# A change to a kernel

A Trainium2 kernel in raw Bass. Each change is traced through the code before it is run; then its result is given, and at the end why.

## The inputs

From the reference program:

~~~python
D_MODEL = 1024
BATCH = 1
SEQ = 2048
DEPTH = 2
DEC_BATCH = 8
DEC_SEQ = 1
PAST_LEN = 2048
PAGE_SIZE = 128
N_A = DEPTH // 2
N_B = DEPTH - N_A
N_HEADS = 16
HEAD_DIM = 64
N_KV = 2
GROUP = N_HEADS // N_KV
D_MAIN = N_HEADS * HEAD_DIM
D_RNN = D_MAIN
N_BLOCKS = 16
BLOCK_W = D_RNN // N_BLOCKS
CONV_W = 4
LRU_C = 8.0
WINDOW = 128
ROPE_THETA = 10000.0
N_MEM = 256
MEM_HEADS = 4
MEM_HD = 128
D_MEMW = MEM_HEADS * MEM_HD
D_IN = 2 * D_MAIN + 2 * D_MEMW
D_CAT = D_MAIN + D_MEMW
EPS = 1e-6
NEG = -1e30
kernel_name = "hawk_yoco_swa_sink_memxattn_step"
_drawn_inputs = setup_inputs
def setup_inputs(seed: int = 0) -> dict:
    key = jax.random.key(seed)
    ks = jax.random.split(key, 25)
    nrm = jax.random.normal
    a0 = jax.random.uniform(ks[20], (N_A, D_RNN), minval=0.9, maxval=0.999)
    return {
        'x_prompt': nrm(ks[0], (BATCH, SEQ, D_MODEL), jnp.float32),
        'x_sample': nrm(ks[1], (DEC_BATCH, DEC_SEQ, D_MODEL), jnp.float32),
        'cache_mem_k': nrm(ks[2], (DEPTH, DEC_BATCH, N_MEM, MEM_HEADS, MEM_HD), jnp.float32),
        'cache_mem_v': nrm(ks[3], (DEPTH, DEC_BATCH, N_MEM, MEM_HEADS, MEM_HD), jnp.float32),
        'state_lru_h': 0.5 * nrm(ks[4], (N_A, DEC_BATCH, D_RNN), jnp.float32),
        'state_conv': nrm(ks[5], (N_A, DEC_BATCH, CONV_W - 1, D_RNN), jnp.float32),
        'cache_win_k': nrm(ks[6], (DEC_BATCH, WINDOW, N_KV, HEAD_DIM), jnp.float32),
        'cache_win_v': nrm(ks[7], (DEC_BATCH, WINDOW, N_KV, HEAD_DIM), jnp.float32),
        'mem_prompt': nrm(ks[8], (BATCH, N_MEM, D_MODEL), jnp.float32),
        'norm_g': 1.0 + 0.05 * nrm(ks[9], (DEPTH, D_MODEL), jnp.float32),
        'w_in': nrm(ks[10], (DEPTH, D_MODEL, D_IN), jnp.float32) * D_MODEL ** -0.5,
        'w_out': nrm(ks[11], (DEPTH, D_CAT, D_MODEL), jnp.float32) * D_CAT ** -0.5,
        'mem_norm_g': 1.0 + 0.05 * nrm(ks[12], (DEPTH, D_MODEL), jnp.float32),
        'w_mem_kv': nrm(ks[13], (DEPTH, D_MODEL, 2 * D_MEMW), jnp.float32) * D_MODEL ** -0.5,
        'conv_w': nrm(ks[14], (N_A, CONV_W, D_RNN), jnp.float32) * CONV_W ** -0.5,
        'conv_b': 0.02 * nrm(ks[15], (N_A, D_RNN), jnp.float32),
        'lru_wa': nrm(ks[16], (N_A, N_BLOCKS, BLOCK_W, BLOCK_W), jnp.float32) * BLOCK_W ** -0.5,
        'lru_ba': 0.1 * nrm(ks[17], (N_A, D_RNN), jnp.float32),
        'lru_wx': nrm(ks[18], (N_A, N_BLOCKS, BLOCK_W, BLOCK_W), jnp.float32) * BLOCK_W ** -0.5,
        'lru_bx': 0.1 * nrm(ks[19], (N_A, D_RNN), jnp.float32),
        'lru_lambda': jnp.log(a0) - jnp.log1p(-a0),
        'kv_norm_g': 1.0 + 0.05 * nrm(ks[21], (D_MODEL,), jnp.float32),
        'w_kv': nrm(ks[22], (D_MODEL, 2 * N_KV * HEAD_DIM), jnp.float32) * D_MODEL ** -0.5,
        'sinks': 0.5 * nrm(ks[23], (N_B, N_HEADS), jnp.float32),
        'final_g': 1.0 + 0.05 * nrm(ks[24], (D_MODEL,), jnp.float32),
    }
def setup_inputs(seed=0):
    import zlib
    import numpy as np
    out = dict(_drawn_inputs(seed))
    spreads = {}
    factors = {}
    for name, (base, spread) in spreads.items():
        noise = np.random.default_rng([zlib.crc32(name.encode()), seed]).standard_normal(out[name].shape)
        drawn = base * np.exp(spread * noise) if base else spread * noise
        out[name] = __import__('jax').numpy.asarray(drawn.astype(out[name].dtype))
    for name, factor in factors.items():
        out[name] = (out[name] * factor).astype(out[name].dtype)
    return out
~~~

## The kernel

This version passes the check below. Parts that the changes do not touch are left out, as marked.

~~~python
import numpy as np
import concourse.bass as bass
from concourse import mybir
from contextlib import ExitStack
F32 = mybir.dt.float32
F32R = mybir.dt.float32r
ALU = mybir.AluOpType
ACT = mybir.ActivationFunctionType
AX_X = mybir.AxisListType.X
D = 1024
KT = D // 128
T = 2048
TT = T // 128
NS = 8
TA = T + NS
CH = 512
NCH = T // CH
# ... lines 18 to 22 left out
M = 256
# ... lines 24 to 33 left out
class Chain:
    def __init__(self, eng, sem, base=0):
        self.eng, self.sem, self.base, self.n = eng, sem, base, 0
    def link(self, ins):
        ins.then_inc(self.sem, 1)
        self.n += 1
        self.eng.wait_ge(self.sem, self.base + self.n)
class Mem:
    def __init__(self, nc, ctx):
# ... lines 43 to 45 left out
        self.HI = base
        self.WS = self.HI + KT * T * 4
        self.LO = self.WS + 8 * KT * 128 * 4
        self.WK = self.LO + KT * T * 4
# ... lines 50 to 75 left out
        q = KT * CH * 4
        self.hi = [self.at(f"x_hi{c}", [128, KT, CH], self.HI + q * c, F32R) for c in range(NCH)]
        self.lo = [self.at(f"x_lo{c}", [128, KT, CH], self.LO + q * c, F32R) for c in range(NCH)]
        self.HI3, self.LO3 = self.HI + 3 * q, self.LO + 3 * q
        self.hn = [self.at(f"hn{c}", [128, KT, CH], p) for c, p in enumerate((self.V0, self.V0 + q, self.HI3, self.LO3))]
        s = KT * 256 * 4
        self.w_raw = [self.at(f"w_raw{p}", [128, KT, 256], self.WS + 2 * s * p) for p in range(2)]
        self.w_lo = [self.at(f"w_lo{p}", [128, KT, 256], self.WS + 2 * s * p, F32R) for p in range(2)]
        self.w_hi = [self.at(f"w_hi{p}", [128, KT, 256], self.WS + 2 * s * p + s, F32R) for p in range(2)]
        z = NI * 128 * 4
        self.z_raw = [self.at(f"z_raw{p}", [128, NI, 128], self.WS + 2 * s * p) for p in range(2)]
        self.z_lo = [self.at(f"z_lo{p}", [128, NI, 128], self.WS + 2 * s * p, F32R) for p in range(2)]
        self.z_hi = [self.at(f"z_hi{p}", [128, NI, 128], self.WS + 2 * s * p + z, F32R) for p in range(2)]
        self.z_x = [self.at(f"z_x{p}", [128, D], self.WS + 2 * s * p + 2 * z) for p in range(2)]
        self.wo_hi = self.at("wo_hi", [128, NI, D], self.HI, F32R)
        self.wo_raw = self.at("wo_raw", [128, NI, D], self.LO)
        self.wo_lo = self.at("wo_lo", [128, NI, D], self.LO, F32R)
        self.psum = ctx.enter_context(nc.psum_tensor("bank", [128, 8, 512], F32))
        self.bank = [self.psum[:, i, :] for i in range(8)]
        self.z_d = nc.dram_tensor("z_scratch", (NI, 128, T), F32).ap()
        self.x1_d = nc.dram_tensor("x1_scratch", (TA, D), F32).ap()
        self.srow_d = nc.dram_tensor("srow_scratch", (2 * NS, 2 * CAT + 256), F32).ap()
        self.kmt_d = nc.dram_tensor("kmt_scratch", (128, NMH * M), F32).ap()
    @staticmethod
    def size(shape):
        return -(-int(np.prod(shape[1:])) * 4 // 32) * 32
    def at(self, name, shape, off, dt=F32):
        size = int(np.prod(shape[1:])) * 4
        assert off + size <= 229344, (name, off + size)
        return self.nc.alloc_sbuf_tensor_at(name, shape, dt, offset=off)
def bc(ap, n):
    return ap.unsqueeze(ap.ndim).broadcast_to(list(ap.shape) + [n])
def scale_weights(nc, m, g, p, gain):
    return nc.gpsimd.tensor_tensor(m.w_raw[p][:, :, :], m.w_raw[p][:, :, :], bc(gain, 256), ALU.mult)
# ... lines 110 to 121 stand in the diff
    xm = m.at("mm_x", [128, 2, D], V0 + 20512)
    raw = m.at("mm_raw", [128, KT, M], m.LO3)
    hh = [m.at("mm_hh0", [128, KT, M], m.HI3, F32R), m.at("mm_hh1", [128, KT, M], V0 + 20512, F32R)]
    hl = [m.at("mm_hl0", [128, KT, M], m.HI3 + 8192, F32R), m.at("mm_hl1", [128, KT, M], V0 + 28704, F32R)]
    nat = m.at("mk_nat", [128, 2, 256], V0 + 36896)
    kst = [m.at(f"mk_st{i}", [128, 2, 256], V0 + 49184 + 2048 * i) for i in range(2)]
    kmt, vm = m.at("kmt0", [128, NMH, M], V0 + 40992), m.at("vm0", [128, 2, DMEM], V0 + 45088)
    rows = m.at("rows", [NR, D], V0 + 45088)
    sp = m.at("sp", [128, 6, KT], V0 + 53280)
    pp = m.bank[0].rearrange("p (k r) -> p k r", k=KT)
    st = m.stat
    n_of = lambda t: 128 if t < TT else NS
    srcs = [(R_CW, 4, A["conv_w"][0]), (R_CB, 1, A["conv_b"]), (R_BA, 1, A["lru_ba"]), (R_BX, 1, A["lru_bx"]),
            (R_LAM, 1, A["lru_lambda"]), (R_G, 2, A["norm_g"]), (R_KVG, 1, A["kv_norm_g"].unsqueeze(0)),
            (R_MG, 2, A["mem_norm_g"]), (R_ST, 24, A["state_conv"][0].rearrange("b k d -> (b k) d")),
            (R_H0, 8, A["state_lru_h"][0])]
# ... lines 138 to 153 stand in the diff
            if not is_k(i):
                s.dma_start(memory_out(outs["mem_v"], l, pair), vm[:, :, 256 * pair:256 * pair + 256] if l == 0 else kst[pair][:, :, :]).then_inc(mk_st, 16)
                return
            if l == 1:
                s.dma_start(m.kmt_d[:, 512 * pair:512 * pair + 512], kst[pair][:, :, :].rearrange("p h c -> p (h c)")).then_inc(mk_kt[pair], 16)
            s.wait_ge(mk_na, nth_k(i) + 1)
            s.dma_start(memory_out(outs["mem_k"], l, pair), nat[:, :, :]).then_inc(mk_nst, 16)
        s.dma_start(xm[:, :, :], A["mem_prompt"][0].rearrange("(t p) d -> p t d", p=128)).then_inc(mm_ld, 16)
        for r, n, src in srcs:
            s.dma_start(rows[r:r + n, :], src).then_inc(ld, 16)
# ... lines 164 to 175 stand in the diff
                    s.dma_start(m.sink_col[b * NH:(b + 1) * NH, :], A["sinks"].rearrange("a h -> h a")).then_inc(ld, 16)
            if i >= 2:
                store(i - 2)
    def sync_end(s):
        for i in (NMK - 2, NMK - 1):
            store_v(s, i)
    def store_v(s, i):
        s.wait_ge(mk_ev, i + 1)
        s.dma_start(memory_out(outs["mem_v"], 1, i % 2), kst[i % 2][:, :, :]).then_inc(mk_st, 16)
    def pool(g):
        g.memset(m.ident[:, :], 0.0).then_inc(ids, 1)
        g.memset(m.pick[:, :], 0.0).then_inc(ids, 1)
        g.memset(m.eps, EPS).then_inc(ids, 1)
        g.memset(m.tmask[:, :, :], 0.0).then_inc(ids, 1)
        g.memset(m.neg, NEG).then_inc(ids, 1)
        g.wait_ge(ids, 5)
        g.affine_select(out=m.ident[:, :], in_=m.ident[:, :], compare_op=ALU.not_equal, fill=1.0,
                        base=0, pattern=[[-1, 128]], channel_multiplier=1).then_inc(ids, 1)
        g.affine_select(out=m.pick[:, :], in_=m.pick[:, :], compare_op=ALU.is_ge, fill=1.0,
                        base=0, pattern=[[-1, 128]], channel_multiplier=1).then_inc(ids, 1)
        g.affine_select(out=m.tmask[:, 0, :], in_=m.tmask[:, 0, :], compare_op=ALU.is_ge, fill=1.0,
                        base=0, pattern=[[1, 128]], channel_multiplier=-1).then_inc(ids, 1)
        g.affine_select(out=m.tmask[:, 1, :], in_=m.tmask[:, 1, :], compare_op=ALU.is_gt, fill=1.0,
# ... lines 199 to 213 stand in the diff
            if t >= 12:
                act.wait_ge(x_tr, t - 1)
            elif t >= 2:
                act.wait_ge(x_ss, t - 1)
            nc.scalar.activation((junk if t < 12 else y)[t % 2][0:n, :], xin[t % 3][0:n, :], ACT.Square,
                                 accum_out=st[0:n, t % 4:t % 4 + 1]).then_inc(x_ss, 1)
        def roots(t, n):
            act.wait_ge(x_ss, t + n)
            r = n_of(t)
            nc.scalar.activation(st[0:r, 4 + t % 4:4 + t % 4 + n], st[0:r, t % 4:t % 4 + n], ACT.Sqrt, bias=m.eps[0:r, :], scale=1.0 / D).then_inc(x_rt, n)
        def high(t):
            n = n_of(t)
            act.wait_ge(x_tr, t + 1)
            for h in range(2):
                src = m.bank[4 + 2 * (t % 2) + h].rearrange("p (k c) -> p k c", k=4)[:, :, 0:n]
                dst = (m.hi[t // 4][:, 4 * h:4 * h + 4, t % 4 * 128:(t % 4 + 1) * 128] if t < TT else m.xs[:, 4 * h:4 * h + 4, 0:NS])
                nc.scalar.activation(dst, src, ACT.Copy).then_inc(x_hi, 1)
        def natural(i):
            act.wait_ge(mk_nt, nth_k(i) + 1)
            if nth_k(i):
                act.wait_ge(mk_nst, 16 * nth_k(i))
            nc.scalar.activation(nat[:, :, :], m.bank[2 + nth_k(i) % 2].rearrange("p (t c) -> p t c", t=2), ACT.Copy).then_inc(mk_na, 1)
        act.wait_ge(mm_ld, 16)
        for t in range(2):
            nc.scalar.activation(junk[t][:, :], xm[:, t, :], ACT.Square, accum_out=st[:, 12 + t:13 + t]).then_inc(mm_ss, 1)
            act.wait_ge(mm_ss, t + 1)
        act.wait_ge(ids, 5)
        nc.scalar.activation(st[:, 14:16], st[:, 12:14], ACT.Sqrt, bias=m.eps, scale=1.0 / D).then_inc(mm_ss, 1)
        weights_hi(0)
        act.wait_ge(mm_tr, 1)
        for b in range(4):
            i = nc.scalar.activation(raw[:, 2 * b:2 * b + 2, :], m.bank[4 + b].rearrange("p (k c) -> p k c", k=2), ACT.Copy)
# ... lines 246 to 249 left out
        for i in range(NMK):
# ... lines 251 to 253 left out
            if i + 1 < NMK:
# ... lines 255 to 268 left out
    def vector(v, c):
# ... lines 270 to 277 left out
        def memory_lo(l):
            for k in range(KT):
                v.wait_ge(mm_hh, l * KT + k + 1)
                nc.vector.scalar_tensor_tensor(hl[l][:, k, :], raw[:, k, :], m.prm[:, k, R_MG + l:R_MG + l + 1],
# ... lines 282 to 291 left out
        def low(t):
            n = n_of(t)
            for h in range(2):
# ... lines 295 to 298 left out
                dst, hi = ((m.lo[t // 4][:, e, at], m.hi[t // 4][:, e, at]) if t < TT else (m.xs[:, e, NS:2 * NS], m.xs[:, e, 0:NS]))
                i = nc.vector.tensor_tensor(dst, src, hi.bitcast(F32), ALU.subtract)
            i.then_inc(x_lo, 1)
        def memory_evac(i):
            l, pair = i // 4, i % 2
            v.wait_ge(mk_done, i + 1)
            if l == 1 and not is_k(i):
                v.wait_ge(mk_kt[pair], 16)
# ... lines 307 to 310 left out
        for i in range(NMK):
# ... lines 312 to 322 left out
        memory_evac(NMK - 1)
# ... lines 324 to 330 left out
        nc.vector.tensor_tensor(sp[:, 0, :], lam, sp[:, 2, :], ALU.min).then_inc(soft, 1)
        v.wait_ge(exp_r, 1)
        c.link(nc.vector.tensor_scalar(sp[:, 3, :], sp[:, 1, :], 2.0, None, ALU.add))
        c.link(nc.vector.reciprocal(sp[:, 3, :], sp[:, 3, :]))
        c.link(nc.vector.tensor_tensor(sp[:, 3, :], sp[:, 3, :], sp[:, 1, :], ALU.mult))
        c.link(nc.vector.tensor_tensor(sp[:, 4, :], sp[:, 3, :], sp[:, 3, :], ALU.mult))
        c.link(nc.vector.tensor_scalar(sp[:, 5, :], sp[:, 4, :], 1.0 / 15, 1.0 / 13, ALU.mult, ALU.add))
        for q in (11, 9, 7, 5, 3, 1):
            c.link(nc.vector.tensor_tensor(sp[:, 5, :], sp[:, 5, :], sp[:, 4, :], ALU.mult))
            c.link(nc.vector.tensor_scalar(sp[:, 5, :], sp[:, 5, :], 1.0 / q, None, ALU.add))
        c.link(nc.vector.tensor_tensor(sp[:, 5, :], sp[:, 5, :], sp[:, 3, :], ALU.mult))
        c.link(nc.vector.tensor_scalar(sp[:, 2, :], sp[:, 2, :], 0.0, None, ALU.max))
        c.link(nc.vector.scalar_tensor_tensor(sp[:, 5, :], sp[:, 5, :], 2.0, sp[:, 2, :], ALU.mult, ALU.add))
        nc.vector.tensor_scalar(m.dvp[:, :, 0], sp[:, 5, :], -4.0, None, ALU.mult)
        nc.vector.tensor_scalar(m.dvp[:, :, 1], sp[:, 5, :], 4.0, None, ALU.mult)
        nc.vector.tensor_scalar(m.dvp[:, :, 2], m.prm[:, :, R_BA], 0.5, None, ALU.mult)
        c.link(nc.vector.tensor_scalar(m.dvp[:, :, 3], m.prm[:, :, R_BX], 0.5, None, ALU.mult))
        return c.base + c.n
    def tensor(pe):
        def flip(t):
            n = n_of(t)
            pe.wait_ge(x_y, t + 1)
            if t >= 2:
                pe.wait_ge(x_lo, t - 1)
            else:
                pe.wait_ge(mm_raw, 1)
            for k in range(KT):
                last = nc.tensor.transpose(m.bank[4 + 2 * (t % 2) + k // 4][:, (k % 4) * 128:(k % 4) * 128 + n],
# ... lines 359 to 365 stand in the diff
            for h in range(2):
                for k in range(KT):
# ... lines 368 to 378 stand in the diff
        def natural(i):
            pe.wait_ge(mk_ev, i + 1)
            if nth_k(i) >= 2:
                pe.wait_ge(mk_na, nth_k(i) - 1)
            kt = kmt[:, 2 * (i % 2):2 * (i % 2) + 2, :] if i < 4 else kst[i % 2][:, :, :]
            for mt in range(2):
                for h in range(2):
                    last = nc.tensor.transpose(m.bank[2 + nth_k(i) % 2][:, 256 * mt + 128 * h:256 * mt + 128 * h + 128],
                                               kt[:, h, mt * 128:(mt + 1) * 128], m.ident[:, :])
            last.then_inc(mk_nt, 1)
        pe.wait_ge(ids, 6)
        pe.wait_ge(ld, 16 * len(srcs))
        for k in range(KT):
            last = nc.tensor.transpose(pp[:, k, 0:NR], rows[:, k * 128:(k + 1) * 128], m.ident[0:NR, 0:NR])
        last.then_inc(pr_tr, 1)
        for t in range(2):
            pe.wait_ge(mm_x, t + 1)
            for k in range(KT):
                last = nc.tensor.transpose(m.bank[4 + k // 2][:, (k % 2) * 256 + 128 * t:(k % 2) * 256 + 128 * t + 128],
                                           xm[:, t, k * 128:(k + 1) * 128], m.ident[:, :])
        last.then_inc(mm_tr, 1)
        pe.wait_ge(prm, 1)
        memory(0)
        for i in range(NMK):
            flip(2 * i)
            flip(2 * i + 1)
            if i + 1 < NMK:
                memory(i + 1)
# ... lines 407 to 409 left out
    return dict(sync=sync, sync_end=sync_end, pool=pool, scalar=scalar, vector=vector, softplus=softplus, tensor=tensor,
                x_ss=x_ss, x_rt=x_rt, x_y=x_y, x_tr=x_tr, mk_hi=mk_hi, mk_lo=mk_lo, mk_nt=mk_nt, mk_na=mk_na, soft=soft, prm=prm, ld=ld, x_lo=x_lo, mk_done=mk_done, mk_ev=mk_ev, mk_st=mk_st, mk_nst=mk_nst, mk_kt=mk_kt,
                kmt=kmt, vm=vm, n_ld=len(srcs) + 1 + NS)
def items(nc, m, sem, l, A, st, prior=None):
    P = f"it{l}_"
    names = ("w_sc w_hi w_lo b_done g_done b_free g_free kv_ld s_done m_ready e_done p_ready t_done pta_ready "
             "ptv_ready o_done z_ready gz_free n_done n_free zeros").split()
    names += ("ach uc_ready ri_done q2_ready sq_ready a_ready" if l == 0 else
              "cs_ld q_ready d_ready es_done x_cur kc_ld k_ready v_tr v_ready wk_t wk_r wk_out").split()
    B = {n: 0 for n in names}
    if l == 0:
        S = {n: sem(P + n) for n in names}
        loaded, row_stored = ([sem(f"{P}{n}{p}") for p in range(2)] for n in ("w_loaded", "row_stored"))
        stored = [sem(f"{P}stored{p}") for p in range(4)]
    else:
        S = {n: prior["S"][n] if n in prior["S"] else st[n] if n in st else sem(P + n) for n in names}
        loaded, row_stored, stored = prior["loaded"], prior["row_stored"], prior["stored"]
        B.update({n: NCH * NI for n in ("b_done", "g_done", "b_free", "g_free", "z_ready", "gz_free")},
                 **{n: NI for n in ("w_sc", "w_hi", "w_lo", "n_done", "n_free")},
# ... lines 429 to 433 left out
    after = lambda n, count: (S[n], B[n] + count)
    bd_ld = [sem(P + f"bd_ld{p}") for p in range(2)] if l == 0 else None
# ... lines 436 to 439 left out
    gth, gh = buf("gth", [128, CH], 0), buf("gh", [128, CH], 2048)
    gz = [buf(f"gz{i}", [128, CH], 4096 + 2048 * i) for i in range(NG)]
    if l == 0:
        u_sb, uc = buf("u_sb", [128, 3 + T], 8192), buf("uc", [128, CH], 16416)
        thr, thi, tt_, m1, a2, q2 = (buf(n, [128, CH], 18464 + 2048 * k) for k, n in enumerate(("thr", "thi", "tt", "m1", "a2", "q2")))
        aa, hh = ([buf(f"{n}{i}", [128, CH], o + 2048 * i) for i in range(2)] for n, o in (("aa", 30752), ("hh", 34848)))
        bd = [[buf(f"bd{p}{g}", [128, 128], 38944 + 1024 * p + 512 * g) for g in range(2)] for p in range(2)]
        kmt, vm = st["kmt"], st["vm"]
        qT, PTm, Pm = buf("qT", [128, CH], 24608), buf("PTm", [128, 2, CH], 26656), buf("Pm", [128, 4, M], 34848)
        vh = [buf(f"vh{i}", [128, 2, 128], 32800 + 1024 * i) for i in range(2)]
    else:
        kT, kV = buf("kT", [128, (TT + 1) * 128], 12288), buf("kV", [128, TT + 1, 128], 12288 + (TT + 1) * 512)
        qT, vh = buf("qT", [128, CH], 29696), [buf(f"vh{i}", [128, 2, 128], 31744 + 1024 * i) for i in range(2)]
        Pm, PTm = buf("Pm", [128, 4, M], 33792), buf("PTm", [128, 2, CH], 37888)
        kmt, vm = buf("kmt", [128, NMH, M], 41984), buf("vm", [128, 2, DMEM], 46080)
        kraw, krot, kcs, vT, wk = buf("kraw", [128, CH], 33792), buf("krot", [128, CH], 35840), buf("kcs", [128, 2, CH], 37888), gh, buf("wk", [128, 128], 35840)
        qraw, cs, qf = buf("qraw", [128, CH], 29696), buf("cs", [128, 2, CH], 44032), [buf(f"qf{i}", [128, CH], 48128 + 2048 * i) for i in range(2)]
        X, PTs = buf("X", [128, 8, W], 39936), buf("PTs", [128, 2, 2, CH], 31744)
# ... lines 458 to 463 left out
    NW = NI + l
# ... lines 465 to 472 left out
    def before(i, p, c, n=1):
# ... lines 474 to 477 left out
    def load_w(s, w):
        s.dma_start(m.w_raw[w % 2][:, :, :], A["w_items"][l][w]).then_inc(loaded[w % 2], 16)
    def load_bd(s, i, p):
        for g, w in enumerate(("lru_wa", "lru_wx")):
# ... lines 482 to 488 left out
    def weights_low(g, w):
        g.wait_ge(S["w_hi"], B["w_hi"] + w + 1)
        g.tensor_tensor(m.w_lo[w % 2][:, :, :], m.w_raw[w % 2][:, :, :], m.w_hi[w % 2][:, :, :].bitcast(F32),
                        ALU.subtract).then_inc(S["w_lo"], 1)
    def weights_act(act, w):
        act.wait_ge(S["w_sc"], B["w_sc"] + w + 1)
        nc.scalar.activation(m.w_hi[w % 2][:, :, :], m.w_raw[w % 2][:, :, :], ACT.Copy).then_inc(S["w_hi"], 1)
    def project(pe, kind, i, p, b, c, ready=None):
        ps, w = (PB, PG)[b], item(kind, i, p)
        if b == 0 and c == 0:
            pe.wait_ge(S["w_lo"], B["w_lo"] + w + 1)
        pe.wait_ge(*after("b_free" if b == 0 else "g_free", proj(kind, i, p, c) + 1))
        for k in range(KT):
            if ready and b == 0:
                ready(pe, c, k)
            a, al = (x[w % 2][:, k, 128 * b:128 * b + 128] for x in (m.w_hi, m.w_lo))
            x, xl = m.hi[c][:, k, :], m.lo[c][:, k, :]
            for q, (s_, r_) in enumerate(((a, x), (a, xl), (al, x))):
                last = nc.tensor.matmul(ps, s_, r_, start=(k == 0 and q == 0), stop=(k == KT - 1 and q == 2))
        last.then_inc(S["b_done" if b == 0 else "g_done"], 1)
    def project_samples(pe, kind, i, p):
# ... lines 510 to 513 left out
        for k in range(KT):
            for t in (m.w_hi, m.w_lo):
                last = nc.tensor.matmul(ps[0:2 * NS, 0:256], m.xs[:, k, :], t[w % 2][:, k, :],
                                        start=(k == 0 and t is m.w_hi), stop=(k == KT - 1 and t is m.w_lo))
        last.then_inc(S["n_done"], 1)
    def evac_samples(act, kind, i, p):
# ... lines 520 to 523 left out
        nc.scalar.activation(row[w % 2][:, :], row_bank[kind][0:2 * NS, 0:256], ACT.Copy).then_inc(S["n_free"], 1)
# ... lines 525 to 528 left out
    def evac_gate(act, kind, i, p, c):
        act.wait_ge(S["g_done"], B["g_done"] + proj(kind, i, p, c) + 1)
        act.wait_ge(S["gz_free"], B["gz_free"] + chunk(kind, i, p, c) + 1)
        nc.scalar.activation(gh[:, :], PG, ACT.Copy, scale=0.5)
        nc.scalar.activation(gth[:, :], PG, ACT.Tanh, scale=0.5).then_inc(S["g_free"], 1)
    def evac_branch(act, kind, i, p, c, dst, scale=1.0):
        act.wait_ge(S["b_done"], B["b_done"] + proj(kind, i, p, c) + 1)
        nc.scalar.activation(dst, PB, ACT.Copy, scale=scale).then_inc(S["b_free"], 1)
# ... lines 537 to 546 left out
    def store_z(s, kind, i, p, c):
        g = chunk(kind, i, p, c)
        s.wait_ge(S["z_ready"], B["z_ready"] + g + 1)
        s.dma_start(m.z_d[item(kind, i, p) - l, :, c * CH:(c + 1) * CH], gz[g % NG][:, :]).then_inc(stored[g % NG], 16)
# ... lines 551 to 579 left out
    def mem_flip_act(act, i, p, c):
        act.wait_ge(S["t_done"], B["t_done"] + chunk("mem", i, p, c) + 1)
        nc.scalar.activation(PTm[:, 0, :], T0, ACT.Copy).then_inc(S["pta_ready"], 1)
# ... lines 583 to 585 left out
    def mem_max(v, chn, i, p, c):
        v.wait_ge(S["s_done"], B["s_done"] + chunk("mem", i, p, c) + 1)
        for b in range(2):
            r = nc.vector.reduce_max(mx[:, 2 * b:2 * b + 2], (S0, S1)[b].rearrange("p (t k) -> p t k", t=2), AX_X)
        chn.link(r)
        nc.vector.tensor_scalar(negm[:, 0:4], mx[:, 0:4], -MEM_SCALE, None, ALU.mult).then_inc(S["m_ready"], 1)
    def mem_norm(v, chn, i, p, c):
        v.wait_ge(S["e_done"], B["e_done"] + 4 * (chunk("mem", i, p, c) + 1))
        chn.link(nc.vector.reciprocal(rinv[:, 0:4], rs[:, 0:4]))
        for t in range(4):
            r = nc.vector.tensor_scalar(Pm[:, t, :], Pm[:, t, :], rinv[:, t:t + 1], None, ALU.mult)
        r.then_inc(S["p_ready"], 1)
    def mem_result(v, i, p, c):
        v.wait_ge(S["o_done"], B["o_done"] + chunk("mem", i, p, c) + 1)
        gate_result(v, "mem", i, p, c, S2)
    MEM = [(j // 8, j // 4 % 2, j % 4) for j in range(G)]
    def mem_pe(pe, ready=None, between=None):
        for q, (i, p, c) in enumerate(MEM):
            project(pe, "mem", i, p, 0, c, ready if q < NCH else None)
            if q == 0 and between:
                between(pe)
            project(pe, "mem", i, p, 1, c)
            if q:
                mem_flip(pe, *MEM[q - 1])
            mem_scores(pe, i, p, c)
            if q:
                mem_values(pe, *MEM[q - 1])
            if c == NCH - 1:
                project_samples(pe, "mem", i, p)
    def mem_act(act, between=None):
        for q, (i, p, c) in enumerate(MEM):
            if q:
                if q == 1 and l == 1:
                    act.wait_ge(S["wk_out"], B["wk_out"] + 32)
                mem_exp(act, *MEM[q - 1])
            evac_branch(act, "mem", i, p, c, qT[:, :])
            if q == 0 and between:
                between(act)
            evac_gate(act, "mem", i, p, c)
            if q:
                mem_flip_act(act, *MEM[q - 1])
            if c == 1:
                weights_act(act, item("mem", i, p) + 1)
            if c == NCH - 1:
                evac_samples(act, "mem", i, p)
    def mem_head(v, chn, q):
        mem_max(v, chn, *MEM[q])
        if q:
            mem_result(v, *MEM[q - 1])
        gate_product(v, "mem", *MEM[q])
        mem_norm(v, chn, *MEM[q])
        mem_flip_dve(v, *MEM[q])
    def mem_dve(v, chn):
        for q, (i, p, c) in enumerate(MEM):
            if c == 0:
                if q == 0:
                    v.wait_ge(*((st["mk_ev"], 8) if l == 0 else after("kv_ld", 32)))
                nc.vector.tensor_copy(vh[p][:, :, :], vm[:, :, (2 * i + p) * 128:(2 * i + p + 1) * 128])
            if q:
                mem_head(v, chn, q - 1)
    def mem_sp(s):
        for q, (i, p, c) in enumerate(MEM):
            if c == 0:
                w = item("mem", i, p)
                if w >= 1:
                    s.wait_ge(S["n_done"], B["n_done"] + w)
                    load_w(s, w + 1)
# ... lines 653 to 657 left out
    def lru_pe(pe):
        for q, (i, p, c) in enumerate(LRU):
# ... lines 660 to 675 left out
    def lru_act(act, ahead):
        par = m.lru_par
        chn = Chain(act, S["ach"])
        for q, (i, p, c) in enumerate(LRU):
# ... lines 680 to 684 left out
            evac_branch(act, "main", i, p, c, u_sb[:, 3 + c * CH:3 + (c + 1) * CH])
            if c == 0:
                chn.link(nc.scalar.activation(par[:, :], m.dvp[:, 2 * i + p, :], ACT.Copy))
# ... lines 688 to 703 left out
    def lru_scan(v, chn, q):
# ... lines 705 to 707 left out
        init = 0.0 if c == 0 else hh[(c + 1) % 2][:, CH - 1:CH]
# ... lines 709 to 711 left out
        if c == NCH - 1:
            nc.vector.tensor_copy(m.out_t[:, 2 * i + p, 0:1], hh[c % 2][:, CH - 1:CH])
    def lru_dve(v, chn, ahead):
        for q, (i, p, c) in enumerate(LRU):
# ... lines 716 to 721 left out
            u = lambda k: u_sb[:, c * CH + k:c * CH + k + CH]
# ... lines 723 to 739 left out
    def lru_sp(s, ahead):
        for q, (i, p, c) in enumerate(LRU):
            if c == 0:
                w = item("main", i, p)
                if w + 1 < NW:
                    s.wait_ge(S["n_done"], B["n_done"] + w)
                    load_w(s, w + 1)
# ... lines 747 to 781 left out
    def kv_act(act, behind):
        for c in range(NCH):
# ... lines 784 to 789 left out
            nc.scalar.activation(vT[:, :], PG, ACT.Copy).then_inc(S["g_free"], 1)
# ... lines 791 to 796 left out
    def kv_values(act, c):
        act.wait_ge(S["v_tr"], B["v_tr"] + c + 1)
        nc.scalar.activation(kV[:, 4 * c + 1:4 * c + 5, :], T0.rearrange("p (t e) -> p t e", t=4), ACT.Copy).then_inc(S["v_ready"], 1)
    def kv_end_act(act):
        kv_values(act, NCH - 1)
        act.wait_ge(S["wk_t"], B["wk_t"] + 1)
        nc.scalar.activation(wk[:, :], T1[:, 0:128], ACT.Copy).then_inc(S["wk_r"], 1)
    def kv_dve(v, chn):
        for c in range(NCH):
# ... lines 806 to 810 left out
            nc.vector.tensor_tensor(kT[:, 128 + c * CH:128 + (c + 1) * CH], kraw[:, :], krot[:, :], ALU.add).then_inc(S["k_ready"], 1)
    def kv_sp(s, outs):
        for c in range(NCH):
            if c:
                s.wait_ge(S["k_ready"], B["k_ready"] + c)
            s.dma_start(kcs[:, :, :], A["rope"][:, :, c * CH:(c + 1) * CH]).then_inc(S["kc_ld"], 16)
        store_samples(s, "kv", 0, 0)
        s.wait_ge(S["wk_r"], B["wk_r"] + 1)
        s.dma_start(outs["wk_p"][0].rearrange("w g d -> w (g d)"), wk[:, :]).then_inc(S["wk_out"], 16)
        s.dma_start(outs["wv_p"][0].rearrange("w g d -> w (g d)"), kV[:, TT, :]).then_inc(S["wk_out"], 16)
# ... lines 821 to 849 left out
    def swa_values(pe, q):
        c = q % NCH
        pe.wait_ge(S["ptv_ready"], B["ptv_ready"] + G + q + 1)
        for t in range(4):
            for kt in range(2):
                for h in range(2):
                    last = nc.tensor.matmul(T0[64 * h:64 * h + 64, t * 128:(t + 1) * 128], kV[:, 4 * c + t + kt, 64 * h:64 * h + 64],
                                            PTs[:, h, kt, t * 128:(t + 1) * 128], start=(kt == 0), stop=(kt == 1))
# ... lines 858 to 880 left out
    def swa_current(act, q):
# ... lines 882 to 884 left out
        nc.scalar.activation(X[:, :, :], s_cur, ACT.Copy).then_inc(S["x_cur"], 1)
# ... lines 886 to 985 left out
    def swa_sp(s, ahead):
        def table(q):
# ... lines 988 to 992 left out
            s.dma_start(cs[:, :, :], A["rope"][:, :, q % 4 * CH:(q % 4 + 1) * CH]).then_inc(S["cs_ld"], 16)
        for q in range(NQ + 2):
            if q < NQ and q % 4 == 0 and q < NQ - 4:
                w = item("main", *ipc(q)[:2])
                s.wait_ge(S["n_done"], B["n_done"] + w)
                load_w(s, w + 1)
# ... lines 999 to 1020 left out
    return dict(S=S, after=after, z_all_stored=z_all_stored, rows_all_stored=rows_all_stored, G=G, NG=NG, NQ=NQ, NW=NW, PB=PB, PG=PG, loaded=loaded, stored=stored, row_stored=row_stored, load_w=load_w, z_stored=z_stored,
# ... lines 1022 to 1027 left out
def samples(nc, m, sem, l, A, outs, it, prior=None):
    P = f"sm{l}_"
    names = "rows_ld rows_tr rows_ev k_ld v_ld qd_zero qd_r sc_d mx_r ex_d pr_r pt_d pt_e pv_d zs_r".split()
    signals = {n: sem(P + n) for n in names} if l == 0 else prior["signals"]
# ... lines 1032 to 1038 left out
    places = [(m.HI3, m.LO3)[b // 4] + 4096 * (b % 4) if l == 0 else m.V0 + 4096 * b for b in range(NS)]
# ... lines 1040 to 1045 left out
    st = m.at(P + "st", [128, 16], V + 2432)
# ... lines 1047 to 1049 left out
    if l == 0:
        gate_ld, gate_uc, gate_d, gate_sum, gate_th, gate_arg, gate_ex, q2_r, q2_sq, st_t, st_e, st_out = (sem(P + s) for s in
            "gate_ld gate_uc gate_d gate_sum gate_th gate_arg gate_ex q2_r q2_sq st_t st_e st_out".split())
        a = lambda name, k: m.at(P + name, [128, KT, NS], H + 12288 + 256 * k)
        uc, t1, thr, thi, ea, et, m1, a2, q2, h = (a(s, k) for k, s in enumerate(("uc", "t1", "thr", "thi", "ea", "et", "m1", "a2", "q2", "h")))
        bd = m.at(P + "bd", [128, KT, 2, 64], m.V0 + 46080)
        states = m.at(P + "states", [20, D], m.V0 + 46080)
        R, I = (A7[:, 64 * b:64 * b + 64].rearrange("p (k s) -> p k s", k=KT) for b in range(2))
# ... lines 1058 to 1060 left out
    else:
        win_ld, win_v, win_cs, win_new, win_q, win_sc, win_st, win_tr, win_mx, win_ex, win_pr, win_ptd, win_pt, win_pv, win_out = (sem(P + s) for s in
# ... lines 1063 to 1069 left out
        sT, wp, wpT = (a(n, [128, 128], 4 + k) for k, n in enumerate(("sT", "wp", "wpT")))
        W4, W5 = m.bank[4], m.bank[5]
    def sp(s, step):
        if step == 0:
            it["rows_all_stored"](s)
            s.wait_ge(*it["after"]("z_ready", NI * NCH))
# ... lines 1076 to 1079 left out
            if l == 0:
                for q, w in enumerate(("lru_wa", "lru_wx")):
# ... lines 1082 to 1113 left out
    def pe(pe, step):
        if step == 0:
            pe.wait_ge(rows_ld, one + 16)
            pe.wait_ge(*it["after"]("z_ready", NI * NCH))
# ... lines 1118 to 1186 left out
    def act(act, step):
        if step == 0:
            act.wait_ge(rows_tr, n1 + 1)
            nc.scalar.activation(m.bs[:, :, :], flip[:, :, 0, :], ACT.Copy)
            if l == 1:
                nc.scalar.activation(q0[:, 0:KT, :], flip[:, NMH:NI, 0, :], ACT.Copy)
                nc.scalar.activation(q0[:, KT, :], A6[:, 192:192 + NS], ACT.Copy)
            nc.scalar.activation(m.gh_s[:, :, :], flip[:, :, 1, :], ACT.Copy, scale=0.5)
# ... lines 1195 to 1299 left out
def output(nc, m, sem, l, A, outs, it, sm, prior=None):
    P = f"op{l}_"
    V0 = m.V0
    after, NW = it["after"], it["NW"]
    names = "whi wlo zhi zlo mmd xn ss yn".split()
    if l == 0:
        w_ld, z_ld, x_ld, sx = ([sem(f"{P}{n}{i}") for i in range(k)] for n, k in (("w_ld", 3), ("z_ld", 2), ("x_ld", 3), ("sx", 3)))
        signals = {n: sem(P + n) for n in names}
# ... lines 1308 to 1312 left out
    if l == 0:
        tr, hev, used, sp_hi, sp_lo, sp_lop, xs_hi, xs_lo = (sem(P + s) for s in "tr hev used sp_hi sp_lo sp_lop xs_hi xs_lo".split())
# ... lines 1315 to 1318 left out
    else:
        fgl = sem(P + "fgl")
        xs = [m.at(P + f"x{i}", [128, D], m.HI3 + 4096 * i) for i in range(2)]
        ys = [m.at(P + f"y{i}", [128, D], m.HI3 + 8192 + 4096 * i) for i in range(2)]
        fg = m.at(P + "fg", [128, D], m.LO3)
        place = lambda t: t % 2
    st = m.stat
# ... lines 1326 to 1338 left out
    def load_w(s, g):
        s.wait_ge(*after("g_done", NCH * (NW - 1) + g + 1))
        s.dma_start(m.wo_raw[:, 4 * g:4 * g + 4, :], A["w_out"][l, 4 * g:4 * g + 4].rearrange("k p n -> p k n")).then_inc(w_ld[g], 16)
    def weights_act(act, g):
        act.wait_ge(w_ld[g], w_0 + 16)
        for k in range(4 * g, 4 * g + 4):
            nc.scalar.activation(m.wo_hi[:, k, :], m.wo_raw[:, k, :], ACT.Copy).then_inc(whi, 1)
# ... lines 1346 to 1349 left out
    def load_z(s, t):
        if t % 4 == 0:
            it["z_stored"](s, NCH * (NI - 1) + t // 4)
        if t < 2:
            s.wait_ge(*after("n_done", NW - 1 + t))
# ... lines 1355 to 1357 left out
    def load_x(s, t):
        if l == 1 and t < 2:
            s.wait_ge(*after("g_done", NCH * NW))
# ... lines 1361 to 1366 left out
    def split_act(act, t):
# ... lines 1368 to 1370 left out
        nc.scalar.activation(m.z_hi[slot(t)][:, :, :], m.z_raw[slot(t)][:, :, :], ACT.Copy).then_inc(zhi, 1)
# ... lines 1372 to 1374 left out
    def ahead_sp(s, q):
        if 29 <= q <= 31:
            load_w(s, q - 29)
# ... lines 1378 to 1395 left out
    def sync(s, finish):
        if l == 1:
            s.dma_start(fg[:, :], A["final_g"].unsqueeze(0).broadcast_to([128, D])).then_inc(fgl, 16)
        for t in range(TT + 1):
            step(sm["sp"], s, t)
            if l == 0:
                s.wait_ge(xn, 2 * na + 2 * (t + 1))
                s.dma_start(xdst(t), x_of(t)[0:rows(t), :]).then_inc(sx[place(t)], 16)
            if t + 2 < TT:
                load_z(s, t + 2)
            if t + 2 <= TT:
                load_x(s, t + 2)
            if l == 1:
                s.wait_ge(yn, na + t + 1)
                s.dma_start(xdst(t), y_of(t)[0:rows(t), :]).then_inc(sx[t % 2], 16)
            finish(s, t)
# ... lines 1412 to 1414 left out
    def flipped(act, u):
        act.wait_ge(tr, u + 1)
        if u == 0:
            act.wait_ge(*after("z_ready", NI * NCH))
# ... lines 1419 to 1423 left out
        for h in range(2):
            src = m.bank[4 + h].rearrange("p (k c) -> p k c", k=4)[:, :, 0:rows(u)]
            if u < TT:
                i = nc.scalar.activation(m.hn[u // 4][:, 4 * h:4 * h + 4, u % 4 * 128:(u % 4 + 1) * 128], src, ACT.Copy)
            else:
                i = nc.scalar.activation(m.xs[:, 4 * h:4 * h + 4, 0:NS], src, ACT.Copy)
        i.then_inc(hev if u < TT else xs_hi, 1)
    def chunk_act(act, c):
# ... lines 1432 to 1434 left out
        for j in range(4):
            nc.scalar.activation(m.hi[c][:, 2 * j:2 * j + 2, :], m.hn[c][:, 2 * j:2 * j + 2, :], ACT.Copy).then_inc(sp_hi, 1)
    def chunk_low(g, tensor_tensor, c, done):
        for j in range(4):
            g.wait_ge(sp_hi, 4 * c + j + 1)
            e = slice(2 * j, 2 * j + 2)
            tensor_tensor(m.lo[c][:, e, :], m.hn[c][:, e, :], m.hi[c][:, e, :].bitcast(F32), ALU.subtract).then_inc(done, 1)
# ... lines 1442 to 1497 left out
    def flip(pe, u):
# ... lines 1499 to 1501 left out
        else:
            pe.wait_ge(*after("n_free", NW + 1))
# ... lines 1504 to 1508 left out
    def product(t, h, k, first, end):
# ... lines 1510 to 1512 left out
        for q, (s_, r_) in enumerate(((a, wh), (a, wl), (b, wh))):
            last = nc.tensor.matmul(bank(t, h)[0:n, :], s_, r_, start=(first and q == 0), stop=(end and q == 2))
        return last
    def half(pe, t, h):
# ... lines 1517 to 1521 left out
        if t == 0:
            pe.wait_ge(*after(("b_free", "g_free")[h], NCH * NW + 1))
        elif t == 1 and h == 0:
            pe.wait_ge(*(after("a_ready", 32) if l == 0 else after("m_ready", it["G"] + it["NQ"])))
# ... lines 1526 to 1556 left out
        made.update(flip=flip, flipped=flipped, chunk_act=chunk_act, chunk_low=chunk_low, chunk_ready=chunk_ready, samples_low=samples_low,
                    sp_lo=sp_lo, sp_lop=sp_lop, xs_lo=xs_lo)
    return made
def build(nc, A, outs):
    with ExitStack() as ctx:
        m = Mem(nc, ctx)
        sem = lambda name: nc.alloc_semaphore(name=name)
        A["mem_v"] = outs["mem_v"]
        st = start(nc, m, sem, A, outs)
        st.update(soft_n=23, xs_ready=(st["x_lo"], TT + 1))
        it0 = items(nc, m, sem, 0, A, st)
        sm0 = samples(nc, m, sem, 0, A, outs, it0)
        op0 = output(nc, m, sem, 0, A, outs, it0, sm0)
        again = dict(k_ready="x_y", v_tr="x_tr", v_ready="x_rt", x_cur="x_ss", wk_t="mk_nt", wk_r="mk_na", es_done="mk_hi", d_ready="mk_lo")
        ended = dict(x_y=TT + 1, x_tr=TT + 1, x_rt=TT + 1, x_ss=TT + 1, mk_nt=4, mk_na=4, mk_hi=8, mk_lo=8)
        it1 = items(nc, m, sem, 1, A, dict({n: st[o] for n, o in again.items()}, ended={n: ended[o] for n, o in again.items()},
                                           xs_ready=(op0["xs_lo"], 1)), it0)
        sm1 = samples(nc, m, sem, 1, A, outs, it1, sm0)
        op1 = output(nc, m, sem, 1, A, outs, it1, sm1, op0)
        chain = sem("chain")
        def between_layers_sp(s, t):
            if t == 8:
                for p in range(2):
                    s.wait_ge(st["mk_kt"][p], 16)
                s.wait_ge(st["mk_st"], 16 * 4)
                s.dma_start(it1["kmt"][:, :, :].rearrange("p h m -> p (h m)"), m.kmt_d).then_inc(it1["S"]["kv_ld"], 16)
                s.dma_start(it1["vm"][:, :, :], A["mem_v"][1, 0].rearrange("(t p) h d -> p t (h d)", p=128)).then_inc(it1["S"]["kv_ld"], 16)
            if t in (TT - 2, TT - 1):
                s.wait_ge(op0["mmd"], 2 * (t + 1))
                s.wait_ge(op0["yn"], t + 1)
                s.wait_ge(op0["sx"][t % 2], 16 * (TT // 2))
                it1["load_w"](s, t - (TT - 2))
# ... lines 1589 to 1597 stand in the diff
                it0["mem_sp"](s)
                it0["lru_sp"](s, op0["ahead_sp"])
                op0["sync"](s, between_layers_sp)
                op0["stored"](s)
                s.wait_ge(op0["yn"], TT + 1)
                it1["kv_sp"](s, outs)
                it1["mem_sp"](s)
                it1["swa_sp"](s, op1["ahead_sp"])
                op1["sync"](s, lambda s, t: None)
                op1["stored"](s)
                s.wait_ge(st["mk_nst"], 16 * 4)
                s.wait_ge(*it1["after"]("wk_out", 32))
            @block.gpsimd
            def _(g):
                bd, u_sb = it0["zeroed"]
                for p in range(2):
                    for q in range(2):
                        for r in range(2):
                            g.memset(bd[p][q][64 * r:64 * r + 64, 64 * (1 - r):64 * (1 - r) + 64], 0.0).then_inc(it0["S"]["zeros"], 1)
                g.wait_ge(it0["S"]["zeros"], 8)
                st["pool"](g)
                for w in range(NI):
                    it0["weights_scale"](g, w)
                    it0["weights_low"](g, w)
                    if w == 1:
                        g.wait_ge(st["x_lo"], TT + 1)
                        g.memset(u_sb[:, 0:3], 0.0).then_inc(it0["S"]["zeros"], 1)
                op0["weights_pool"](g)
                sm0["pool"](g)
# ... lines 1627 to 1642 left out
            def _(act):
                it0["free_banks"](act)
                st["scalar"](act)
                it0["weights_act"](act, 0)
                it0["mem_act"](act)
                it0["lru_act"](act, op0["ahead_act"])
# ... lines 1649 to 1659 left out
            def _(v):
                c = Chain(v, chain)
                it0["free_gate"](v)
                st["vector"](v, c)
                assert st["softplus"](v) == st["soft_n"]
                it0["mem_dve"](v, c)
                it0["lru_dve"](v, c, op0["ahead_dve"])
# ... lines 1667 to 1673 left out
            def _(pe):
# ... lines 1675 to 1679 left out
                it0["mem_pe"](pe, chunk_ready)
                it0["lru_pe"](pe)
# ... lines 1682 to 1695 left out
_INS = ["x_prompt", "x_sample", "cache_mem_k", "cache_mem_v", "state_lru_h", "state_conv", "cache_win_k", "cache_win_v",
        "mem_prompt", "norm_g", "w_out", "mem_norm_g", "w_mem_kv", "conv_w", "conv_b", "lru_wa", "lru_ba",
# ... lines 1698 to 1722 left out
def kernel(**inputs):
# ... lines 1724 to 1726 left out
    arrays, A = {}, {}
# ... lines 1728 to 1732 left out
    laid["w_mem_kv"] = np.stack([by_partition(w[:, 256 * q:256 * q + 256]) for w in laid["w_mem_kv"] for q in range(4)])
# ... lines 1734 to 1739 left out
    for name, a in laid.items():
        arrays[f"in_{name}"] = a
        A[name] = nc.dram_tensor(f"in_{name}", a.shape, mybir.dt.from_np(a.dtype), kind="ExternalInput").ap()
# ... lines 1743 to 1751 left out
~~~

## The check

Each version is built for the chip and then run in the instruction-level simulator with its race detector on. The run must end, and the outputs must be finite and agree with the reference within bounds. A version can fail by a data race, a semaphore race, a deadlock, NaN or inf, wrong values, a read of memory that it has not written, or a refusal by the build. The simulator fills memory that was never written with NaN and refuses most reads of bytes that still belong to an earlier tile.

## Change 1, to the kernel above

~~~diff
--- before.py
+++ after.py
@@ -110,12 +110,16 @@
 def start(nc, m, sem, A, outs):
     ld, ids, pr_tr, prm, soft, exp_r = (sem("su_" + s) for s in ("ld", "ids", "tr", "prm", "soft", "exp"))
     mm_ld, mm_ss, mm_x, mm_tr, mm_raw, mm_hh, mm_hl = (sem("mm_" + s) for s in ("ld", "ss", "x", "tr", "raw", "hh", "hl"))
-    mk_ld, mk_kt = ([sem(f"mk_{n}{p}") for p in range(2)] for n in ("ld", "kt"))
+    mk_ld, mk_kt = ([sem(f"mk_{n}{p}") for p in range(k)] for n, k in (("ld", 5), ("kt", 2)))
     mk_hi, mk_lo, mk_done, mk_ev, mk_nt, mk_na, mk_nst, mk_st = (sem("mk_" + s) for s in ("hi", "lo", "done", "ev", "nt", "na", "nst", "st"))
     x_ld = [sem(f"in_ld{i}") for i in range(3)]
     x_ss, x_rt, x_y, x_tr, x_hi, x_lo = (sem("in_" + s) for s in ("ss", "rt", "y", "tr", "hi", "lo"))
     V0 = m.V0
     NMK = 8
+    SLOT = (0, 1, 2, 3, 0, 1, 4, 1)
+    w_raw, w_lo, w_hi = ([*own, *(m.at(f"mk_{n}{p}", [128, KT, 256], o + d, dt) for p, o in enumerate((m.HI + 2 * KT * CH * 4, m.LO + 2 * KT * CH * 4, m.HI3)))]
+                         for n, own, d, dt in (("raw", m.w_raw, 0, F32), ("lo", m.w_lo, 0, F32R), ("hi", m.w_hi, 8192, F32R)))
+    nth_in = lambda i: SLOT[:i + 1].count(SLOT[i])
     xin = [m.at(f"in_x{i}", [128, D], V0 + 4096 * i) for i in range(3)]
     y = [m.at(f"in_y{i}", [128, D], V0 + 12288 + 4096 * i) for i in range(2)]
     junk = [m.at(f"in_junk{i}", [128, D], m.LO3 + 8192 + 4096 * i) for i in range(2)]
@@ -138,16 +142,16 @@
     is_k = lambda i: i % 4 < 2
     nth_k = lambda i: 2 * (i // 4) + i % 4
     memory_out = lambda o, l, pair: o[l, 0].rearrange("(t p) h d -> p t (h d)", p=128)[:, :, 256 * pair:256 * pair + 256]
-    def sync(s):
+    def sync(s, first_item):
         def load_x(t):
             if t >= 3:
                 s.wait_ge(x_y, t - 2)
             src = A["x_prompt"][0, t * 128:(t + 1) * 128, :] if t < TT else A["x_sample"].rearrange("b s d -> (b s) d")
             s.dma_start(xin[t % 3][0:n_of(t), :], src).then_inc(x_ld[t % 3], 16)
         def load_w(i):
-            if i >= 2:
-                s.wait_ge(mk_done, i - 1)
-            s.dma_start(m.w_raw[i % 2][:, :, :], A["w_mem_kv"][i]).then_inc(mk_ld[i % 2], 16)
+            if i >= 4:
+                s.wait_ge(mk_done, (1, 2, 4, 6)[i - 4])
+            s.dma_start(w_raw[SLOT[i]][:, :, :], A["w_mem_kv"][i]).then_inc(mk_ld[SLOT[i]], 16)
         def store(i):
             l, pair = i // 4, i % 2
             s.wait_ge(mk_ev, i + 1)
@@ -164,12 +168,17 @@
         load_w(0)
         for t in range(3):
             load_x(t)
+        for i in (1, 2, 3):
+            load_w(i)
         for i in range(NMK):
-            if i + 1 < NMK:
-                load_w(i + 1)
             for t in (2 * i + 3, 2 * i + 4):
                 if t <= TT:
                     load_x(t)
+            if i in (0, 1, 3, 5):
+                load_w({0: 4, 1: 5, 3: 6, 5: 7}[i])
+            if i == 4:
+                s.wait_ge(mk_done, 5)
+                first_item(s)
             if i == 0:
                 s.dma_start(m.sink_bc[:, :], A["sinks"].broadcast_to([128, NH])).then_inc(ld, 16)
                 for b in range(NS):
@@ -199,15 +208,15 @@
                         base=0, pattern=[[-1, 128]], channel_multiplier=1).then_inc(ids, 1)
         for i in range(NMK):
             g.wait_ge(mk_hi, i + 1)
-            g.tensor_tensor(m.w_lo[i % 2][:, :, :], m.w_raw[i % 2][:, :, :], m.w_hi[i % 2][:, :, :].bitcast(F32),
+            g.tensor_tensor(w_lo[SLOT[i]][:, :, :], w_raw[SLOT[i]][:, :, :], w_hi[SLOT[i]][:, :, :].bitcast(F32),
                             ALU.subtract).then_inc(mk_lo, 1)
     def scalar(act):
         def memory_hi(l):
             for k in range(KT):
                 nc.scalar.activation(hh[l][:, k, :], raw[:, k, :], ACT.Copy, scale=m.prm[:, k, R_MG + l:R_MG + l + 1]).then_inc(mm_hh, 1)
         def weights_hi(i):
-            act.wait_ge(mk_ld[i % 2], 16 * (i // 2 + 1))
-            nc.scalar.activation(m.w_hi[i % 2][:, :, :], m.w_raw[i % 2][:, :, :], ACT.Copy).then_inc(mk_hi, 1)
+            act.wait_ge(mk_ld[SLOT[i]], 16 * nth_in(i))
+            nc.scalar.activation(w_hi[SLOT[i]][:, :, :], w_raw[SLOT[i]][:, :, :], ACT.Copy).then_inc(mk_hi, 1)
         def squares(t):
             n = n_of(t)
             act.wait_ge(x_ld[t % 3], 16 * (t // 3 + 1))
@@ -359,7 +368,7 @@
                                            y[t % 2][0:n, k * 128:(k + 1) * 128], m.ident[0:n, 0:n])
             last.then_inc(x_tr, 1)
         def memory(i):
-            l, p = i // 4, i % 2
+            l, p = i // 4, SLOT[i]
             pe.wait_ge(mk_lo, i + 1)
             if i >= 2:
                 pe.wait_ge(mk_ev, i - 1)
@@ -368,11 +377,11 @@
                     if h == 0 and i % 4 == 0:
                         pe.wait_ge(mm_hl, KT * l + k + 1)
                     if is_k(i):
-                        a, al = (w[p][:, k, 128 * h:128 * h + 128] for w in (m.w_hi, m.w_lo))
+                        a, al = (w[p][:, k, 128 * h:128 * h + 128] for w in (w_hi, w_lo))
                         b, bl = (x[l][:, k, :] for x in (hh, hl))
                     else:
                         a, al = (x[l][:, k, 128 * h:128 * h + 128] for x in (hh, hl))
-                        b, bl = (w[p][:, k, :] for w in (m.w_hi, m.w_lo))
+                        b, bl = (w[p][:, k, :] for w in (w_hi, w_lo))
                     for n, (s_, r_) in enumerate(((a, b), (a, bl), (al, b))):
                         last = nc.tensor.matmul(m.bank[i % 2][:, 256 * h:256 * h + 256], s_, r_, start=(k == 0 and n == 0), stop=(k == KT - 1 and n == 2))
             last.then_inc(mk_done, 1)
@@ -1589,9 +1598,7 @@
         with nc.Block() as block:
             @block.sync
             def _(s):
-                st["sync"](s)
-                s.wait_ge(st["mk_done"], 7)
-                it0["load_w"](s, 0)
+                st["sync"](s, lambda s: it0["load_w"](s, 0))
                 st["sync_end"](s)
                 s.wait_ge(st["mk_done"], 8)
                 it0["load_w"](s, 1)
~~~

### Trace

1. Hunks in order.
 - `start`: `mk_ld` grows from 2 to 5 semaphores. `SLOT = (0,1,2,3,0,1,4,1)` is new. `w_raw`, `w_lo` and `w_hi` gain slots 2, 3 and 4 at HI+2q, LO+2q and HI3. `nth_in` counts the uses of a slot.
 - `sync`: new argument `first_item`; new thresholds in `load_w`; loads 1, 2, 3 early, load 4 at i=0, 5 at i=1, 6 at i=3, 7 at i=5. At i=4 there is a wait for `mk_done` 5, then the first layer-0 item is loaded.
 - `pool`, `weights_hi` and `memory` index by `SLOT`; the banks stay `i % 2`.
 - `build`: the wait for `mk_done` 7 before `it0["load_w"](s, 0)` goes, and the call moves into `sync`.

2. Addresses. q = 8·512·4 = 16384 bytes. One raw buffer is 8·256·4 = 8192 bytes, with `hi` at +8192, so a slot fills exactly 16384. Slot 2 is HI+32768 to HI+49152, the bytes of `m.hi[2]`. Slot 3 is LO+32768 to LO+49152, the bytes of `m.lo[2]`. It ends at LO3, where `mm_raw` starts, and `junk` starts at LO3+8192. Slot 4 is HI3 to HI3+16384, the bytes of `m.hi[3]`, `mm_hh0` and `mm_hl0`. All lie inside ranges already allocated, so no space is added. The tensor names `mk_raw0`, `mk_lo0` and `mk_hi0` clash with no printed tensor (`mk_nat`, `mk_st0`, `mm_raw`).

3. Own reuse of slots. Slot 0 holds items 0 and 4; load 4 waits `mk_done` 1, so item 0 is finished. Slot 1 holds 1, 5, 7; load 5 waits 2 and load 7 waits 6, the ends of items 1 and 5. Slots 2 and 3 are used once. Slot 4 holds item 6, whose load waits 4. `mk_done` is on the last matmul of `memory(i)`, and the Trainium skill's TensorE page states that MATMULs complete in program order. Each slot's readers (ScalarE, then Pool through `mk_hi`, then PE through `mk_lo`) therefore lie behind that count.

4. Does load 6 overwrite a live `hh[0]` or `hl[0]`? Both serve `l = 0`, items 0 to 3. `mk_done >= 4` is the end of item 3. VectorE's `memory_lo(0)` reads and writes are behind PE's wait on `mm_hl`, KT·0+k+1. Items 4 to 7 use index 1, at V0+20512 and V0+28704. The write is ordered.

5. Do the x tiles overwrite slots 2 and 3 while items 2 and 3 still read them? `high(8)` is the first writer of `m.hi[2]` and waits `x_tr` 9, raised by `flip(8)`. PE order is memory(0), flips 0,1, memory(1), flips 2,3, memory(2), flips 4,5, memory(3), flips 6,7, memory(4), flip(8). Items 2 and 3 complete first. `low(8)` reads the `hi` that `high(8)` writes; its wait stands in left-out lines 295 to 298, unchanged, and a read of `hi` in the passing code needs that order. `lo[2]` is therefore behind item 3 too.

6. Slot 4 against `high(12)`: it waits `x_tr` 13. PE runs flips 10, 11, memory(6), then flip(12). Item 6 is complete before any write to `m.hi[3]`. Item 7 sits in slot 1, outside the x buffers.

7. Semaphore values for `mk_ld`: `nth_in` gives 1 for items 0, 1, 2, 3 and 6, 2 for items 4 and 5, and 3 for item 7. The waits are 16, 16, 16, 16, 32, 32, 16, 48. In slot 1, load 5 starts after item 1 finished and load 7 after item 5, so two loads never share a semaphore in flight.

8. Removed wait for 7. It guarded `m.w_raw[0]` when item 6 used slot 0. Now the last user of slot 0 is item 4, and `s.wait_ge(mk_done, 5)` covers it. Item 1 of layer 0 goes into slot 1 after `mk_done` 8, so item 7 is covered. `mem_sp` loads item w + 1 and skips w = 0, so no second load of item 0 or item 1 follows. Pool reaches item 0 after `st["pool"](g)`; ScalarE splits it only after `w_sc`.

9. Can the stronger waits block the sync queue? At i=0 load 4 waits `mk_done` 1 after x loads 3 and 4; memory(0) needs weight 0, `mem_prompt` and the rows, all issued earlier. At i=1 the wait is for memory(1), which needs flips 0 and 1 and weight 1. `store(0)` comes at i=2, while ScalarE's `natural(1)` needs `mk_nst` 16. Memory(1) precedes natural(1): its `kmt` source needs `mk_ev` 2, behind memory(1).

10. At i=3 the wait is `mk_done` 4 with `store(1)` not yet issued. Memory(3) needs `mk_lo` 4 and `mk_ev` 2. `natural(1)` needs `store(0)`, already issued. `store(1)` is first needed by `natural(4)`, `mk_nst` 32, whose source is item 4. X loads to tile 10 are out, beyond tile 5. No cycle appears.

11. At i=4, `mk_done` 5 comes before `store(2)`. Memory(4) needs `mk_ev` 3, weight 4 and tiles 6 and 7, all available. At i=5, `mk_done` 6 comes before `store(3)`. Memory(5) needs `mk_ev` 4, weight 5 and flips 8 and 9; `store(1)`, which `natural(4)` may need, went out at i=3. The evacuation of item 6 waits `mk_kt[0]`, from `store(4)` at i=6, and memory(5) does not need it. The interleaving in left-out lines 251 to 268 and 312 to 322 is unchanged; the printed edges need no later store.

12. Sink loads raise `ld` after the wait for `mk_done` 1. PE passes `ld` 16·len(srcs) before memory(0), so the shared semaphore gains no early increment. No printed wait ahead of memory(0) needs the sinks.

13. Three semaphores are added. The Trainium skill's overview gives 256 per NeuronCore. The printed `sem` calls come to roughly 150 after the change; reuse through `again` shows economy, and the exact margin is not formed here. New operands keep the dtypes and SBUF placement of the old ones, so no operand rule changes.

14. Weighing: the riskiest new access is the load of item 6 over `mm_hh0`, closed by `s.wait_ge(mk_done, ...)` with 4 and, at its later end, by `act.wait_ge(x_tr, t + 1)`. The early load of the first layer-0 item is closed by `mk_done` 5. What remains is the semaphore budget and the left-out interleaving. The forecast is a pass.

Verdict before the run: it passes the check (chance of passing: 87 in 100).

### Result

The version failed with a data race.

~~~text
RaceCondition: Single-core race (core 0)
WRITE(it0_Pm_148) without proper synchronization with prior op READ(mk_nat_119) that updates mk_nst to 64, but this WRITE only waited on mk_nst >= 48. The prior op is SDMA packets on HWDGE queue of SP (qSPDynamicHW) engines 0,1,2,3,4,5,6,7,8,9,10,11,12,13,14,15 (#53 on engine 0).
Prior Instruction I-339 :  SP DMACopy wait:S[mk_na]>=4 out=[dt.float32@out_mem_k_set+131328:[[512, 128], [65536, 2], [1, 256]]] in=[dt.float32@mk_nat_119_set:[[512, 128], [256, 2], [1, 256]]] queue=qSPDynamicHW mode=Copy oob_is_err=True cce_op=AluOpType.bypass single_packet=False ant_dge_precooked=True  update:S[mk_nst]+=16
Current Instruction I-1484 : ACT Activation out=[dt.float32@it0_Pm_148_set+512:[[1024, 128], [1, 256]], dt.float32@stat_57_set+18:[[64, 128], [1, 1]]] in=[dt.float32@bank_set+1536:[[4096, 128], [1, 256]], dt.float32@stat_57_set+10:[[64, 128], [1, 1]], 0.08838834764831845, 0] func=ActivationFunctionType.Exp  update:S[it0_e_done]++1
~~~

## Trying a fix

`nat` occupies V0+36896 to V0+38944. `it0_Pm` starts 34848 into its buffer range; element 512 adds 2048 bytes, so its third 256-column row lands on `nat`. The prior read is the output store in `store(5)`, which takes `mk_nst` from 48 to 64; ScalarE waited only for 48, in `natural(5)`. Before the change, item 0's load followed `store(5)` on SP's queue. Within each ring its writes came after the store's reads, and the load's completion reached ScalarE through Pool and `w_sc`. `first_item(s)` now issues it at i=4, three turns before `store(5)`, so that cover is lost; the item 1 load comes too late for the first `mem_exp`. The repair can make ScalarE wait for 64 before that write. Waiting in `mem_act` at q=1 keeps the early load.

~~~diff
--- before.py
+++ after.py
@@ -625,4 +625,6 @@
         for q, (i, p, c) in enumerate(MEM):
             if q:
+                if q == 1 and l == 0:
+                    act.wait_ge(st["mk_nst"], 64)
                 if q == 1 and l == 1:
                     act.wait_ge(S["wk_out"], B["wk_out"] + 32)
~~~

All four stores of `nat` raise `mk_nst` by 16, so 64 covers the last read before `mem_exp` writes `Pm`. VectorE's later writes of `Pm` and `hh1` follow through `e_done`. `store(5)` needs `mk_na` 4, which ScalarE raises inside `st["scalar"]`, before this wait, so no cycle appears. The other stores read `vm` and `kst`, beyond the printed layer-0 work buffers. A dependence in left-out lines on the old load order remains the main risk. Chance of passing: 88 in 100.

The patched version passed the check.

The pass confirms that the `mk_nst` 64 wait at q=1 cures the fault; the patched version was not run on a chip. The early load stays; the first layer-0 Exp, ScalarE's work behind it and whatever depends on that work now wait for the last `nat` store. The forecast's "beyond the printed layer-0 work buffers" is false: the layer-0 sample tensors `bd` and `states` start at V0+46080, inside `vm`, and both, 4096 bytes long, reach into the first `kst`.

## Why change 1 failed

Deciding rule: a compute engine's write over a DMA's source needs that DMA's completion, or a wait on something ordered after its reads. The Trainium skill's DMA page states that a later descriptor's completion implies earlier reads have finished within one queue of one engine. Both transfers have 128 partitions and use 16 engines, so that rule supported the old order. Pool's wait for the load, in `weights_scale`, and the body of `mem_exp` stand in left-out lines; the race message names the write and the store that it did not wait for. Change 1 without the patch leaves no such order, so a chip could store wrong `mem_k` data.

The trace in hindsight. Step 8 stopped short: "Removed wait for 7. It guarded `m.w_raw[0]` when item 6 used slot 0." It asked only which weight bytes the moved load overwrites. It assumed that the load's old place after `st["sync"]` ordered nothing else.

Listing the DMAs that the load now overtakes would have found the last `nat` store, and a look at the next writer of its source would have found `Pm`.

Step 14 then called the early load closed by `mk_done` 5. That value closes the slot reuse, not the `nat` read, so the conclusion was too wide. Steps 9 to 11 followed the stores only for deadlock, not for who reuses their source afterwards. The slot arithmetic and load thresholds in steps 3 and 7 recount correctly.

To carry over. When a DMA load is moved earlier on its queue, list the DMAs it now overtakes. For each, find the next writer of its source bytes and the wait that orders that writer: for the full completion of that DMA, or of one that stays behind it on the same rings. The moved load's semaphore may have been the only link.
